# Rescheduling of the weight-block splitting across the prologue and the unrolled pipeline iterations of both layers

A Trainium2 kernel in raw Bass, reviewed for correctness before it was run.

## The reference

~~~python
import jax, jax.numpy as jnp
from jax import lax
import numpy as np
D_MODEL = 1024
BATCH = 1
SEQ = 2048
DEPTH = 2
HEAD_DIM = 64
NORM_EPS = 1e-6
GM_HEADS = 4
GM_WIDTH = GM_HEADS * HEAD_DIM
GM_CHUNK = 128
GLA_HEADS = 4
GLA_DV = HEAD_DIM
GLA_DK = HEAD_DIM // 2
GLA_WIDTH = GLA_HEADS * GLA_DV
GLA_KEY_WIDTH = GLA_HEADS * GLA_DK
GLA_GATE_RANK = 16
GLA_TAU = 16.0
GLA_CHUNK = 16
SWA_Q_HEADS = 8
SWA_KV_HEADS = 2
SWA_GROUP = SWA_Q_HEADS // SWA_KV_HEADS
SWA_WIDTH = SWA_Q_HEADS * HEAD_DIM
SWA_KV_WIDTH = SWA_KV_HEADS * HEAD_DIM
SWA_WINDOW = 128
SWA_BLOCK = 128
ROPE_THETA = 10000.0
D_MIX = GM_WIDTH + GLA_WIDTH + SWA_WIDTH
IN_SPLITS = (GM_WIDTH, GM_WIDTH, GM_WIDTH,
             GLA_KEY_WIDTH, GLA_KEY_WIDTH, GLA_WIDTH,
             GLA_GATE_RANK, GLA_WIDTH,
             SWA_WIDTH, SWA_KV_WIDTH, SWA_KV_WIDTH, SWA_WIDTH)
D_IN = 3 * GM_WIDTH + 2 * GLA_KEY_WIDTH + 2 * GLA_WIDTH + GLA_GATE_RANK + 2 * SWA_WIDTH + 2 * SWA_KV_WIDTH
kernel_name = "hybrid_sgu_gla_swa_sink_block"
def rms_norm(x, g):
    xf = x.astype(jnp.float32)
    y = xf * lax.rsqrt(jnp.mean(xf * xf, axis=-1, keepdims=True) + NORM_EPS)
    return (y * g.astype(jnp.float32)).astype(x.dtype)
def layer_norm(x, g, b):
    xf = x.astype(jnp.float32)
    mu = jnp.mean(xf, axis=-1, keepdims=True)
    xc = xf - mu
    y = xc * lax.rsqrt(jnp.mean(xc * xc, axis=-1, keepdims=True) + NORM_EPS)
    return (y * g.astype(jnp.float32) + b.astype(jnp.float32)).astype(x.dtype)
def rope(x, positions):
    d = x.shape[-1]
    half = d // 2
    inv_freq = jnp.power(ROPE_THETA, -jnp.arange(half, dtype=jnp.float32) * 2.0 / d)
    ang = positions.astype(jnp.float32)[..., None] * inv_freq
    cos = jnp.cos(ang)[:, :, None, :]
    sin = jnp.sin(ang)[:, :, None, :]
    xf = x.astype(jnp.float32)
    x1, x2 = xf[..., :half], xf[..., half:]
    return jnp.concatenate([x1 * cos - x2 * sin, x2 * cos + x1 * sin], axis=-1).astype(x.dtype)
def spatial_gating(u, v, ln_g, ln_b, ws, bs):
    b, s, _ = u.shape
    nc = s // GM_CHUNK
    v = layer_norm(v, ln_g, ln_b)
    vc = v.reshape(b, nc, GM_CHUNK, GM_HEADS, HEAD_DIM)
    causal = jnp.tril(jnp.ones((GM_CHUNK, GM_CHUNK), dtype=bool))
    w = jnp.where(causal[None], ws, 0.0).astype(vc.dtype)
    sv = jnp.einsum('htc,bnchd->bnthd', w, vc) + bs.T.astype(vc.dtype)[:, :, None]
    return u * sv.reshape(b, s, GM_WIDTH)
def gated_linear_attention(q, k, v, g_low, wg2, bg, norm_g):
    b, s, _ = q.shape
    nc, L = s // GLA_CHUNK, GLA_CHUNK
    f32 = jnp.float32
    q = q.astype(f32).reshape(b, nc, L, GLA_HEADS, GLA_DK) * (GLA_DK ** -0.5)
    k = k.astype(f32).reshape(b, nc, L, GLA_HEADS, GLA_DK)
    v = v.astype(f32).reshape(b, nc, L, GLA_HEADS, GLA_DV)
    logit = jnp.einsum('bsr,rc->bsc', g_low.astype(f32), wg2.astype(f32)) + bg.astype(f32)
    log_a = jax.nn.log_sigmoid(logit) / GLA_TAU
    G = jnp.cumsum(log_a.reshape(b, nc, L, GLA_HEADS, GLA_DK), axis=2)
    causal = jnp.tril(jnp.ones((L, L), dtype=bool))[:, :, None, None]
    diff = G[:, :, :, None] - G[:, :, None, :]
    decay = jnp.where(causal, jnp.exp(jnp.where(causal, diff, 0.0)), 0.0)
    attn = jnp.einsum('bnthk,bnshk,bntshk->bnhts', q, k, decay)
    o_intra = jnp.einsum('bnhts,bnshv->bnthv', attn, v)
    G_last = G[:, :, -1]
    k_dec = k * jnp.exp(G_last[:, :, None] - G)
    U = jnp.einsum('bnshk,bnshv->bnhkv', k_dec, v)
    chunk_decay = jnp.exp(G_last)
    def step(state, inp):
        a, u_n = inp
        return a[..., None] * state + u_n, state
    s0 = jnp.zeros((b, GLA_HEADS, GLA_DK, GLA_DV), f32)
    _, s_prev = lax.scan(step, s0, (jnp.moveaxis(chunk_decay, 1, 0), jnp.moveaxis(U, 1, 0)))
    s_prev = jnp.moveaxis(s_prev, 0, 1)
    o_inter = jnp.einsum('bnthk,bnhkv->bnthv', q * jnp.exp(G), s_prev)
    o = (o_intra + o_inter).reshape(b, s, GLA_HEADS, GLA_DV)
    o = rms_norm(o, norm_g)
    return o.reshape(b, s, GLA_WIDTH)
def sliding_window_attention(q, k, v, sinks, positions):
    b, s, _ = q.shape
    T = SWA_BLOCK
    nb = s // T
    q = rope(q.reshape(b, s, SWA_Q_HEADS, HEAD_DIM), positions)
    k = rope(k.reshape(b, s, SWA_KV_HEADS, HEAD_DIM), positions)
    v = v.reshape(b, s, SWA_KV_HEADS, HEAD_DIM)
    qb = q.reshape(b, nb, T, SWA_KV_HEADS, SWA_GROUP, HEAD_DIM)
    def band(t):
        tp = jnp.pad(t, ((0, 0), (T, 0), (0, 0), (0, 0))).reshape(b, nb + 1, T, SWA_KV_HEADS, HEAD_DIM)
        return jnp.concatenate([tp[:, :-1], tp[:, 1:]], axis=2)
    kb, vb = band(k), band(v)
    scores = jnp.einsum('bnqhgd,bnkhd->bnhgqk', qb, kb).astype(jnp.float32) * (HEAD_DIM ** -0.5)
    qpos = jnp.arange(nb)[:, None] * T + jnp.arange(T)[None, :]
    kpos = (jnp.arange(nb)[:, None] - 1) * T + jnp.arange(2 * T)[None, :]
    rel = qpos[:, :, None] - kpos[:, None, :]
    mask = (rel >= 0) & (rel < SWA_WINDOW) & (kpos[:, None, :] >= 0)
    scores = jnp.where(mask[None, :, None, None], scores, -jnp.inf)
    sink = jnp.broadcast_to(sinks.astype(jnp.float32).reshape(1, 1, SWA_KV_HEADS, SWA_GROUP, 1, 1),
                            scores.shape[:-1] + (1,))
    probs = jax.nn.softmax(jnp.concatenate([scores, sink], axis=-1), axis=-1)[..., :-1]
    out = jnp.einsum('bnhgqk,bnkhd->bnqhgd', probs.astype(vb.dtype), vb)
    return out.reshape(b, s, SWA_WIDTH)
def hybrid_layer(x, positions, pre_g, w_in, gm_ln_g, gm_ln_b, gm_ws, gm_bs,
                 gla_wg2, gla_bg, gla_norm_g, swa_sinks, w_out, post_g):
    h = rms_norm(x, pre_g)
    proj = jnp.einsum('bsd,dc->bsc', h, w_in)
    split_points = np.cumsum(IN_SPLITS)[:-1].tolist()
    (gm_u, gm_v, gm_z, gla_q, gla_k, gla_v, gla_glr, gla_z,
     swa_q, swa_k, swa_v, swa_z) = jnp.split(proj, split_points, axis=-1)
    y_a = spatial_gating(gm_u, gm_v, gm_ln_g, gm_ln_b, gm_ws, gm_bs) * jax.nn.silu(gm_z)
    y_b = gated_linear_attention(gla_q, gla_k, gla_v, gla_glr, gla_wg2, gla_bg,
                                 gla_norm_g).astype(x.dtype) * jax.nn.silu(gla_z)
    y_c = sliding_window_attention(swa_q, swa_k, swa_v, swa_sinks, positions) * jax.nn.silu(swa_z)
    y = jnp.einsum('bsc,cd->bsd', jnp.concatenate([y_a, y_b, y_c], axis=-1), w_out)
    return x + rms_norm(y, post_g)
def setup_inputs(seed: int = 0) -> dict:
    key = jax.random.key(seed)
    ks = jax.random.split(key, 16)
    f32 = jnp.float32
    x = jax.random.normal(ks[0], (BATCH, SEQ, D_MODEL), f32)
    positions = jnp.broadcast_to(jnp.arange(SEQ, dtype=jnp.int32)[None, :], (BATCH, SEQ))
    pre_g = 1.0 + 0.1 * jax.random.normal(ks[1], (DEPTH, D_MODEL), f32)
    w_in = jax.random.normal(ks[2], (DEPTH, D_MODEL, D_IN), f32) * (D_MODEL ** -0.5)
    gm_ln_g = 1.0 + 0.1 * jax.random.normal(ks[3], (DEPTH, GM_WIDTH), f32)
    gm_ln_b = 0.02 * jax.random.normal(ks[4], (DEPTH, GM_WIDTH), f32)
    gm_ws = jax.random.normal(ks[5], (DEPTH, GM_HEADS, GM_CHUNK, GM_CHUNK), f32) * (GM_CHUNK ** -0.5)
    gm_bs = 1.0 + 0.1 * jax.random.normal(ks[6], (DEPTH, GM_HEADS, GM_CHUNK), f32)
    gla_wg2 = jax.random.normal(ks[7], (DEPTH, GLA_GATE_RANK, GLA_KEY_WIDTH), f32) * (GLA_GATE_RANK ** -0.5)
    gla_bg = 0.1 * jax.random.normal(ks[8], (DEPTH, GLA_KEY_WIDTH), f32)
    gla_norm_g = 1.0 + 0.1 * jax.random.normal(ks[9], (DEPTH, GLA_DV), f32)
    swa_sinks = 0.5 * jax.random.normal(ks[10], (DEPTH, SWA_Q_HEADS), f32)
    w_out = jax.random.normal(ks[11], (DEPTH, D_MIX, D_MODEL), f32) * (D_MIX ** -0.5)
    post_g = 1.0 + 0.1 * jax.random.normal(ks[12], (DEPTH, D_MODEL), f32)
    return {"x": x, "positions": positions, "pre_g": pre_g, "w_in": w_in,
            "gm_ln_g": gm_ln_g, "gm_ln_b": gm_ln_b, "gm_ws": gm_ws, "gm_bs": gm_bs,
            "gla_wg2": gla_wg2, "gla_bg": gla_bg, "gla_norm_g": gla_norm_g,
            "swa_sinks": swa_sinks, "w_out": w_out, "post_g": post_g}
def reference(x, positions, pre_g, w_in, gm_ln_g, gm_ln_b, gm_ws, gm_bs,
              gla_wg2, gla_bg, gla_norm_g, swa_sinks, w_out, post_g):
    h = x
    for l in range(DEPTH):
        h = hybrid_layer(h, positions, pre_g[l], w_in[l], gm_ln_g[l], gm_ln_b[l], gm_ws[l], gm_bs[l],
                         gla_wg2[l], gla_bg[l], gla_norm_g[l], swa_sinks[l], w_out[l], post_g[l])
    return h
_drawn_inputs = setup_inputs
def setup_inputs(seed=0):
    import zlib
    import numpy as np
    out = dict(_drawn_inputs(seed))
    spreads = {}
    factors = {'gm_ln_b': 6.582, 'swa_sinks': 8.0}
    for name, (base, spread) in spreads.items():
        noise = np.random.default_rng([zlib.crc32(name.encode()), seed]).standard_normal(out[name].shape)
        drawn = base * np.exp(spread * noise) if base else spread * noise
        out[name] = __import__('jax').numpy.asarray(drawn.astype(out[name].dtype))
    for name, factor in factors.items():
        out[name] = (out[name] * factor).astype(out[name].dtype)
    return out
~~~

## The kernel before

This version passed the check below.

Parts that the change does not touch are left out, as marked.

~~~python
from contextlib import ExitStack
import numpy as np
import concourse.bass as bass
from concourse import mybir
F32 = mybir.dt.float32
F16 = mybir.dt.float16
I32 = mybir.dt.int32
U32 = mybir.dt.uint32
ALU = mybir.AluOpType
ACT = mybir.ActivationFunctionType
AX = mybir.AxisListType
ABSMAX = bass.bass_isa.ReduceOp.max
P = 128
D_MODEL, SEQ, DEPTH = 1024, 2048, 2
NT = SEQ // P
KC = D_MODEL // P
HEAD = 64
EPS = 1e-6
GM, GLA, SWA = 256, 256, 512
GH, GK = 4, 32
GATE_TAU = 16.0
NSUB, SUB = 4, 32
ROPE_THETA = 10000.0
C_U, C_V, C_Z = 0, 256, 512
C_GQ, C_GK, C_GV, C_GL, C_GZ = 768, 896, 1024, 1280, 1296
C_SQ, C_SK, C_SV, C_SZ = 1552, 2064, 2192, 2320
D_IN = 2832
RANK = C_GZ - C_GL
N_CHUNK = 6
CH = D_IN // N_CHUNK
WG = CH // 2
N_WIN = D_IN // WG
OG = 256
N_WOUT = D_MODEL // OG
RAW_W = max(WG, OG)
H_SCALE = 2.0 ** 10
TOP = 2.0 ** 14
NEG = -1.0e30
TINY = 1.0e-30
EXP_BITS = 0x7F800000
ROUND = 12582912.0
TWO_PI_HI, TWO_PI_LO = 6.28125, 0.0019353071795864769
PI_SAFE = 3.1415925
class Stage:
# ... lines 45 to 48 left out
    def count(self, n, step):
        return n * len(self.steps) + (self.steps.index(step) + 1)
def wait(engine, stage, n, step):
    if isinstance(n, int) and n < 0:
        return
    engine.wait_ge(stage.sem, stage.count(n, step))
def hybrid_trunk(nc, x, positions, pre_g, w_in, gm_ln_g, gm_ln_b, gm_ws, gm_bs, gla_wg2, gla_bg,
                 gla_norm_g, swa_sinks, w_out, post_g, inv_freq, out):
    with ExitStack() as ctx:
        def sb(name, shape, dt=F32):
            return ctx.enter_context(nc.sbuf_tensor(name, shape, dt))
        def bank(name):
            return ctx.enter_context(nc.psum_tensor(name, [P, 512], F32))
        def sem(name):
            return ctx.enter_context(nc.semaphore(name))
        rope_dram = nc.dram_tensor("rope_tables", (NT, P, HEAD), F32, kind="Internal").ap()
        columns = sb("columns", [P, 200])
        used = [0]
        def col(n, *shape):
            at = used[0]
            used[0] += n
            ap = columns[:, at:at + n]
            return ap if not shape else ap.rearrange("p (a b) -> p a b", a=shape[0])
        w_hi = sb("w_hi", [P, KC, D_IN], F16)
        w_lo = sb("w_lo", [P, KC, D_IN], F16)
# ... lines 74 to 80 left out
        wscale = col(2 * KC, 2)
        unscale_in = col(N_WIN)
        unscale_out = col(N_WOUT)
        preg = col(KC)
# ... lines 85 to 137 left out
        state = sb("state", [P, GLA])
        update = q_bd[:, 0:GLA]
        mix = sb("mix", [P, GLA])
        o_sum = col(GH)
# ... lines 142 to 156 left out
        PJ = [bank("PJ0"), bank("PJ1")]
        TR = [bank("TR0"), bank("TR1")]
        SC = [bank("SC0"), bank("SC1")]
        MX = bank("MX")
        GL = bank("GL")
# ... lines 162 to 167 left out
        def halves(ap, n):
            return ap.rearrange("p (n e d) -> p n e d", n=n, e=2)
        params = sem("params_loaded")
        preg_loaded = sem("preg_loaded")
# ... lines 172 to 184 left out
        gmw_t = sem("gm_weights_transposed")
        gmw_ready = sem("gm_weights_ready")
        preg_ready = sem("preg_ready")
        NB = N_WIN + N_WOUT
        v_m = Stage(sem("v_m"), "kmax gmul bmax")
        v_w = Stage(sem("v_w"), "guard bits recip unscale mult lo0 lo1 lo2 lo3")
        a_w = Stage(sem("a_w"), "hi0 hi1 hi2 hi3")
        p_w = Stage(sem("p_w"), "all")
        t_x = Stage(sem("t_x"), "x0 x1")
        a_x = Stage(sem("a_x"), "scale hi0 hi1")
        v_x = Stage(sem("v_x"), "stats aggr msq eps lo0 lo1")
        p_x = Stage(sem("p_x"), "pow")
        t_a = Stage(sem("t_a"), "c0 c1 c2 c3 c4 c5")
        a_a = Stage(sem("a_a"), "c0 c1 c2 c3 c4 c5")
        t_b = Stage(sem("t_b"), "gla gm logit ropeq ropek sc0 at kd sc1 o u pt0a pt0b pv0 pt1a pt1b pv1")
        a_b = Stage(sem("a_b"), "qk low gv vv silu_a silu_b silu_c abs exp ln qT kT kref qref decay kdec kdn"
                                " exp0 sq exp1 sink pt0 pt1 yscale")
        v_l = Stage(sem("v_l"), "stats aggr eps norm gain bias")
        p_l = Stage(sem("p_l"), "pow")
        v_b = Stage(sem("v_b"), "xc xs rq1 rq2 rk1 rk2 gate_u gate_g"
                                " min la cum refs refn sv ya kref qref qbd dlast qdec kdec am"
                                " mask0 max0 neg0 negm0 mask1 max1 neg1 negm1 sinkd um state ored oeps o1 yb"
                                " pt0 pt1 den recip att yc ymax yguard ybits yrecip yscale yun")
        p_b = Stage(sem("p_b"), "o_pow kcopy vcopy")
        t_c = Stage(sem("t_c"), "y0 y1 out0 out1")
        a_c = Stage(sem("a_c"), "hi0 hi1 ev0 ev1")
        v_c = Stage(sem("v_c"), "lo0 lo1 fac stats aggr msq eps post add")
        p_c = Stage(sem("p_c"), "pow")
        N_PARAMS = 7
        def layer_of(n, layer):
            return n // NT if isinstance(n, int) else layer
        def run_pipeline(engine, iteration):
            for layer in range(DEPTH):
                base, last = layer * NT, layer == DEPTH - 1
                first = 3 if layer == 0 else 2
                for i in range(first):
                    n = base + i
                    iteration(n, layer, a=True, b=n >= 1, c=n >= 2, x=True)
                with engine.Fori(first, NT - 1) as i:
                    iteration(i + base, layer, a=True, b=True, c=True, x=True)
                iteration(base + NT - 1, layer, a=True, b=True, c=True, x=not last)
            end = DEPTH * NT
            iteration(end, DEPTH - 1, a=False, b=True, c=True, x=False)
            iteration(end + 1, DEPTH - 1, a=False, b=False, c=True, x=False)
        SPLIT_LAST = {1: [0], 2: [1], 3: [2, 3], 4: [4], 5: [5]}
        SPLIT_FIRST = {1: [6], 2: [7], 3: [8, 9], 4: [10], 5: [11]}
        SPLIT_SECOND = {3: [12], 4: [13], 5: [14], 6: [15]}
        def blocks_at(n, hook):
            if not isinstance(n, int):
                return []
            layer, i = divmod(n, NT)
            if i == NT - 1 and layer + 1 < DEPTH:
                return [(layer + 1, b) for b in SPLIT_LAST.get(hook, [])]
            if i == 0 and 0 < layer < DEPTH:
                return [(layer, b) for b in SPLIT_FIRST.get(hook, [])]
            if i == 1 and layer < DEPTH:
                return [(layer, b) for b in SPLIT_SECOND.get(hook, [])]
            return []
        def before_aggregate(dve):
            dve.memset(unused[:], 0.0)
        block = ctx.enter_context(nc.Block())
        @block.sync
        def _(sp):
            def rows(t):
                return bass.ts(t, P)
            x_rows = x
            sp.dma_start(s_buf[:, 512:528].bitcast(I32), positions.rearrange("b (t p) -> p (b t)", p=P),
                         allow_slow_non_contiguous=True).then_inc(pos_loaded, 16)
            sp.dma_start(s_buf[:, 528:560], inv_freq.broadcast_to([P, HEAD // 2])).then_inc(pos_loaded, 16)
            sp.wait_ge(table_a, 2)
            sp.dma_start(rope_dram.rearrange("t p c -> p t c"),
                         pt[:].rearrange("p (t c) -> p t c", t=NT)).then_inc(rope_stored, 16)
            sp.wait_ge(rope_stored, 16)
            def load_block(layer, b):
                n = layer * NB + b
                wait(sp, v_w, n - 2, "lo3")
                wait(sp, a_w, n - 2, "hi3")
                w, src = ((WG, w_in[layer][:, b * WG:(b + 1) * WG]) if b < N_WIN else
                          (OG, w_out[layer][:, (b - N_WIN) * OG:(b - N_WIN + 1) * OG]))
                sp.dma_start(raw[:, n % 2, :, 0:w],
                             src.rearrange("(k p) c -> p k c", p=P)).then_inc(raw_loaded[n % 2], 16)
            def load_x(n, layer):
                wait(sp, t_x, n - 1, "x1")
                layer = layer_of(n, layer)
                t = n - layer * NT
                if layer:
                    sp.wait_ge(out_stored, 16 * (t + 1))
                sp.dma_start(xt[:], (out if layer else x_rows)[rows(t), :]).then_inc(x_loaded, 16)
            def load_preg(layer):
                wait(sp, v_w, layer * NB - 1, "mult")
                sp.dma_start(preg[:], pre_g[layer].rearrange("(k p) -> p k", p=P),
                             allow_slow_non_contiguous=True).then_inc(preg_loaded, 16)
            def load_params(layer):
                n = layer * NT - 1
                wait(sp, v_b, n, "sinkd")
                wait(sp, a_b, n, "abs")
                wait(sp, t_b, n, "logit")
                sp.dma_start(ln_g[:], gm_ln_g[layer:layer + 1].broadcast_to([P, GM])).then_inc(params, 16)
                sp.dma_start(ln_b[:], gm_ln_b[layer:layer + 1].broadcast_to([P, GM])).then_inc(params, 16)
                sp.dma_start(gm_bias[:], gm_bs[layer].rearrange("h t -> t h"),
                             allow_slow_non_contiguous=True).then_inc(params, 16)
                sp.dma_start(wg2[:], gla_wg2[layer]).then_inc(params, 16)
# ... lines 287 to 297 left out
            def iteration(n, layer, a, b, c, x):
                i = n % NT if isinstance(n, int) else None
                if x:
                    load_x(n + 1, layer)
                if b:
                    j = n - 1
                    t = j - layer_of(j, layer) * NT
                    wait(sp, v_b, j - 1, "xs")
                    sp.dma_start(rope[:], rope_dram[t] if isinstance(t, int) else
                                 rope_dram[bass.ds(t, 1)].rearrange("o p c -> (o p) c")).then_inc(rope_loaded, 16)
                if c:
                    k = n - 2
                    lk = layer_of(k, layer)
                    k_rows = rows(k - lk * NT)
                    wait(sp, v_c, k - 1, "add")
                    sp.dma_start(res[:], (out if lk else x_rows)[k_rows, :]).then_inc(res_loaded, 16)
                new_layer = i == NT - 1 and layer + 1 < DEPTH
                if new_layer:
                    load_preg(layer + 1)
                    load_block(layer + 1, 0)
                    load_block(layer + 1, 1)
                def blocks(*hooks):
                    for hook in hooks:
                        for l, blk in blocks_at(n, hook):
                            if blk not in (0, N_WIN, NB - 1):
                                load_block(l, blk + 1)
                            if blk == N_WIN - 1:
                                load_block(l, blk + 2)
                blocks(1, 2)
                if c:
                    wait(sp, v_c, k, "add")
                    sp.dma_start(out[k_rows, :], ot[:]).then_inc(out_stored, 16)
                if i == 0 and layer and n < NT * DEPTH:
                    load_params(layer)
                if i == 1 and layer and n < NT * DEPTH:
                    load_postg(layer)
                blocks(3)
                if i == 0 and layer and n < NT * DEPTH:
                    load_gm_weights(layer)
                blocks(4, 5, 6)
            load_preg(0)
            load_x(0, 0)
            load_block(0, 0)
            load_block(0, 1)
            load_params(0)
            load_gm_weights(0)
            load_postg(0)
            for b in range(2, N_WIN + 2):
                load_block(0, b)
            run_pipeline(sp, iteration)
            sp.wait_ge(out_stored, 16 * NT * DEPTH)
        @block.tensor
        def _(pe):
            pe.wait_ge(const_ready, 1)
            def transpose_x(n):
                wait(pe, a_x, n, "scale")
                for half in range(2):
                    for q in range(4):
                        k = 4 * half + q
                        mm = pe.transpose(TR[half][:, q * P:(q + 1) * P], xt[:, k * P:(k + 1) * P], ident[:])
                    mm.then_inc(t_x.sem, 1)
            def chunk(n, c):
                if c == 0:
                    wait(pe, a_x, n, "hi1")
                    wait(pe, v_x, n, "lo1")
                for k in range(KC):
                    for part, (h, w) in enumerate(((h_hi, w_hi), (h_hi, w_lo), (h_lo, w_hi))):
                        mm = pe.matmul(PJ[c % 2][:, 0:CH], h[:, k, :], w[:, k, c * CH:(c + 1) * CH],
                                       start=(k == 0 and part == 0), stop=(k == KC - 1 and part == 2))
                mm.then_inc(t_a.sem, 1)
            def out_half(n, half):
                for k in range(KC):
                    for part, (h, w) in enumerate(((y_hi, wo_hi), (y_hi, wo_lo), (y_lo, wo_hi))):
                        mm = pe.matmul(PJ[half][:, :], h[:, k, :], w[:, k, half * 512:(half + 1) * 512],
                                       start=(k == 0 and part == 0), stop=(k == KC - 1 and part == 2))
                mm.then_inc(t_c.sem, 1)
            def scores(half):
                for r in range(2 * half, 2 * half + 2):
                    for g in range(2):
                        rows = slice(g * HEAD, (g + 1) * HEAD)
                        mm = pe.matmul(SC[g][:, (r % 2) * 2 * P:(r % 2 + 1) * 2 * P], qT[rows, r, :], kT[rows, :, :],
                                       start=True, stop=True)
                mm.then_inc(t_b.sem, 1)
            def prob_transposes(half):
                for g in range(2):
                    for c in range(4):
                        r, blk = 2 * half + c // 2, c % 2
                        mm = pe.transpose(TR[g][:, c * P:(c + 1) * P], s4[:, g, r, blk * P:(blk + 1) * P], ident[:])
                    mm.then_inc(t_b.sem, 1)
            def attend(half):
                for g in range(2):
                    for r2 in range(2):
# ... lines 390 to 395 left out
            def iteration(n, layer, a, b, c, x):
# ... lines 397 to 402 left out
                    def wait_out_block(blk):
                        if isinstance(k, int) and k % NT == 0:
                            wait(pe, a_w, k // NT * NB + blk, "hi3")
                            wait(pe, v_w, k // NT * NB + blk, "lo3")
                    if i == 1 and a:
                        pe.wait_ge(gmw_loaded, 16 * (layer + 1))
                        wait(pe, v_x, n, "lo1")
# ... lines 410 to 473 left out
                    if c:
# ... lines 475 to 477 left out
                        if a:
                            wait(pe, a_a, n, "c0")
                        wait_out_block(N_WIN + 1)
                        out_half(k, 0)
                    if b:
# ... lines 483 to 487 left out
                    if c:
                        wait(pe, a_c, k - 1, "ev1")
                        if a:
                            wait(pe, a_a, n, "c1")
                        wait_out_block(N_WIN + 3)
                        out_half(k, 1)
                    if b:
# ... lines 495 to 554 left out
                        wait_block(11)
                        chunk(n, 5)
                    if x:
                        if b:
                            wait(pe, a_b, j, "pt1")
                            wait(pe, v_b, j, "pt1")
                        transpose_x(n + 1)
                    if b:
                        wait(pe, a_b, j, "pt1")
                        wait(pe, v_b, j, "pt1")
                        attend(1)
            run_pipeline(pe, iteration)
        @block.scalar
        def _(act):
            copy = ACT.Copy
            for half in range(2):
                act.wait_ge(table_v, 15)
                act.activation(pt[:].rearrange("p (t e d) -> p t e d", t=NT, e=2)[:, :, half, :],
                               s_buf[:, 1024 + 512 * half:1536 + 512 * half].rearrange("p (t d) -> p t d", t=NT),
                               ACT.Sin).then_inc(table_a, 1)
            def x_scale(n):
                wait(act, p_x, n, "pow")
                act.activation(xt[:], xt[:], copy, scale=x_r[:, 0:1]).then_inc(a_x.sem, 1)
            def x_hi(n):
                wait(act, t_a, n - 1, "c5")
                for half in range(2):
                    wait(act, t_x, n, f"x{half}")
                    act.activation(h_hi[:, 4 * half:4 * half + 4, :], TR[half][:].rearrange("p (k t) -> p k t", k=4),
                                   copy).then_inc(a_x.sem, 1)
            def split_hi(layer, b):
                n = layer * NB + b
                wait(act, v_w, n, "mult")
                if b < N_WIN:
                    wait(act, t_a, layer * NT - 1, f"c{b // 2}")
                else:
                    wait(act, t_c, layer * NT - 1, "out1")
                w, dst = (WG, w_hi[:, :, b * WG:(b + 1) * WG]) if b < N_WIN else \
                         (OG, wo_hi[:, :, (b - N_WIN) * OG:(b - N_WIN + 1) * OG])
                for k in range(KC):
                    mm = act.activation(dst[:, k, :], raw[:, n % 2, k, 0:w], copy, scale=wscale[:, n % 2, k:k + 1])
                    if k % 2:
                        mm.then_inc(a_w.sem, 1)
            x_scale(0)
            x_hi(0)
            for blk in range(N_WIN):
                split_hi(0, blk)
            def iteration(n, layer, a, b, c, x):
                    j, k = n - 1, n - 2
                    def splits(hook):
                        for l, blk in blocks_at(n, hook):
                            split_hi(l, blk)
                    def evac(chunk):
                        wait(act, t_a, n, f"c{chunk}")
                        for g in range(2 * chunk, 2 * chunk + 2):
                            mm = act.activation(pj[:, g * WG:(g + 1) * WG], PJ[chunk % 2][:, (g % 2) * WG:(g % 2 + 1) * WG],
                                                copy, scale=unscale_in[:, g:g + 1])
                        mm.then_inc(a_a.sem, 1)
                    def probs(half):
                        wait(act, v_b, j, f"negm{half}")
                        for g in range(2):
                            for r in range(2 * half, 2 * half + 2):
                                head = 4 * g + r
                                mm = act.activation(s4[:, g, r, :], s4[:, g, r, :], ACT.Exp,
                                                    bias=neg_max[:, head:head + 1],
                                                    accum_out=row_sum[:, head:head + 1])
                        mm.then_inc(a_b.sem, 1)
                    if b:
                        wait(act, t_b, j, "gla")
                        wait(act, v_b, j - 1, "kdec")
                        act.activation(g_qk[:], TR[0][:, 0:2 * P].rearrange("p (e t) -> p e t", e=2), copy).then_inc(a_b.sem, 1)
                        wait(act, t_b, j - 1, "logit")
                        act.activation(g_low[:], TR[0][0:RANK, 2 * P:3 * P], copy).then_inc(a_b.sem, 1)
                        wait(act, t_b, j - 1, "u")
                        act.activation(g_v[:], pj[:, C_GV:C_GV + GLA], copy).then_inc(a_b.sem, 1)
                        wait(act, t_b, j - 1, "pv1")
                        wait(act, p_b, j - 1, "vcopy")
                        act.activation(vv[:, 1, :], pj[:, C_SV:C_SV + P], copy).then_inc(a_b.sem, 1)
                    if c:
                        wait(act, t_b, k, "pv1")
                        for half in range(2):
                            wait(act, t_c, k, f"y{half}")
                            act.activation(y_hi[:, 4 * half:4 * half + 4, :],
                                           TR[1 - half][:].rearrange("p (k t) -> p k t", k=4), copy).then_inc(a_c.sem, 1)
                    if b:
                        wait(act, t_c, j - 1, "y1")
                        if not c:
                            wait(act, a_b, j - 1, "yscale")
                        act.activation(y[:, 0:GM], pj[:, C_Z:C_Z + GM], ACT.Silu).then_inc(a_b.sem, 1)
                        act.activation(y[:, GM:GM + GLA], pj[:, C_GZ:C_GZ + GLA], ACT.Silu).then_inc(a_b.sem, 1)
# ... lines 644 to 688 left out
                    if c:
                        wait(act, v_c, k, "fac")
                        wait(act, v_c, k - 1, "add")
                        if not (isinstance(k, int) and k == 0):
                            act.wait_ge(out_stored, k * 16)
                        for half in range(2):
# ... lines 695 to 744 left out
        def _(dve):
# ... lines 746 to 788 left out
            def split_max(layer, b):
                n = layer * NB + b
                w = WG if b < N_WIN else OG
                dve.wait_ge(raw_loaded[n % 2], 16 * (n // 2 + 1))
                wait(dve, v_m, n - 1, "bmax")
                dve.tensor_reduce(kmax[:], raw[:, n % 2, :, 0:w], AX.X, ALU.max,
                                  apply_absolute_value=True).then_inc(v_m.sem, 1)
                wait(dve, v_m, n, "kmax")
                if b < N_WIN:
                    dve.tensor_tensor(kmax[:], kmax[:], preg_abs[:], ALU.mult).then_inc(v_m.sem, 1)
                else:
                    dve.tensor_copy(kmax[:, 0:1], kmax[:, 0:1]).then_inc(v_m.sem, 1)
                wait(dve, v_m, n, "gmul")
                wait(dve, p_w, n - 2, "all")
                dve.tensor_reduce(bmax[:, n % 2:n % 2 + 1], kmax[:], AX.X, ALU.max).then_inc(v_m.sem, 1)
            def split_scale(layer, b):
                n = layer * NB + b
                power, inverse = wpow[:, 0:1], wpow[:, 1:2]
                wait(dve, v_w, n - 1, "mult")
                wait(dve, p_w, n, "all")
                dve.tensor_scalar(power, gmax[:, n % 2:n % 2 + 1], TINY, None, ALU.max).then_inc(v_w.sem, 1)
                wait(dve, v_w, n, "guard")
                dve.tensor_scalar(power.bitcast(U32), power.bitcast(U32), EXP_BITS, None, ALU.bitwise_and).then_inc(v_w.sem, 1)
                wait(dve, v_w, n, "bits")
                dve.reciprocal(inverse, power).then_inc(v_w.sem, 1)
                if b < N_WIN:
                    wait(dve, a_a, layer * NT - 1, f"c{b // 2}")
                    dve.tensor_scalar(unscale_in[:, b:b + 1], power, 1.0 / (TOP * H_SCALE), None,
                                      ALU.mult).then_inc(v_w.sem, 1)
                else:
                    wait(dve, v_c, layer * NT - 1, "fac")
                    dve.tensor_scalar(unscale_out[:, b - N_WIN:b - N_WIN + 1], power, 1.0 / TOP, None,
                                      ALU.mult).then_inc(v_w.sem, 1)
                wait(dve, v_w, n, "recip")
                gain = preg[:] if b < N_WIN else one[:, 0:1].broadcast_to([P, KC])
                dve.tensor_scalar(wscale[:, n % 2, :], gain, inverse, TOP, ALU.mult, ALU.mult).then_inc(v_w.sem, 1)
            def split_lo(layer, b):
                n = layer * NB + b
                w, hi, lo, at = (WG, w_hi, w_lo, b * WG) if b < N_WIN else (OG, wo_hi, wo_lo, (b - N_WIN) * OG)
                for k in range(KC):
                    if k % 2 == 0:
                        wait(dve, a_w, n, f"hi{k // 2}")
                    ins = dve.scalar_tensor_tensor(lo[:, k, at:at + w], raw[:, n % 2, k, 0:w], wscale[:, n % 2, k:k + 1],
                                                   hi[:, k, at:at + w], ALU.mult, ALU.subtract)
                    if k % 2:
                        ins.then_inc(v_w.sem, 1)
            def prepare_preg(layer):
                dve.wait_ge(preg_loaded, 16 * (layer + 1))
                dve.tensor_scalar(preg_abs[:], preg[:], -1.0, None, ALU.mult).then_inc(preg_ready, 1)
                dve.wait_ge(preg_ready, 2 * layer + 1)
                dve.tensor_tensor(preg_abs[:], preg_abs[:], preg[:], ALU.max).then_inc(preg_ready, 1)
                dve.wait_ge(preg_ready, 2 * layer + 2)
            prepare_preg(0)
            x_stats_of(0)
            x_lo(0)
            for blk in range(N_WIN):
                split_max(0, blk)
                split_scale(0, blk)
                split_lo(0, blk)
            def iteration(n, layer, a, b, c, x):
                    j, k = n - 1, n - 2
                    i = n % NT if isinstance(n, int) else None
                    def splits(hook):
                        for l, blk in blocks_at(n, hook):
                            if l and blk == 0:
                                prepare_preg(l)
                            if blk not in (0, N_WIN):
                                split_lo(l, blk - 1)
                            split_max(l, blk)
                            split_scale(l, blk)
                            if blk in (N_WIN - 1, NB - 1):
                                split_lo(l, blk)
                    def b_wait(step):
                        wait(dve, v_b, j, step)
                    def b_done(ins):
                        ins.then_inc(v_b.sem, 1)
                    def mask_max(half):
                        wait(dve, t_b, j, f"sc{half}")
                        first = isinstance(j, int) and j % NT == 0
                        r2 = slice(2 * half, 2 * half + 2)
                        for g in range(2):
                            ins = dve.tensor_tensor(s4[:, g, r2, :], SC[g][:].rearrange("p (r k) -> p r k", r=2),
                                                    band[:, 0 if first else 1, :].unsqueeze(1).broadcast_to([P, 2, 2 * P]),
                                                    ALU.add)
                        b_done(ins)
                        b_wait(f"mask{half}")
                        heads = [t[:].rearrange("p (g r) -> p g r", g=2)[:, :, r2] for t in (row_max, neg_max, sinks)]
                        wait(dve, v_b, j - 1, "sinkd")
                        b_done(dve.tensor_reduce(heads[0], s4[:, :, r2, :], AX.X, ALU.max))
                        b_wait(f"max{half}")
                        b_done(dve.tensor_tensor(heads[0], heads[0], heads[2], ALU.max))
                        b_wait(f"neg{half}")
                        b_done(dve.tensor_scalar(heads[1], heads[0], -1.0, None, ALU.mult))
                    if i == 1 and a:
                        dve.wait_ge(gmw_t, layer + 1)
                        wait(dve, t_b, layer * NT - 1, "gm")
                        dve.tensor_tensor(gm_wT[:], TR[0][:].rearrange("p (h t) -> p h t", h=GH),
                                          causal[:].unsqueeze(1).broadcast_to([P, GH, P]), ALU.mult).then_inc(gmw_ready, 1)
                    if b:
                        wait(dve, a_a, j, "c5")
                        dve.wait_ge(rope_loaded, 16 * (j + 1))
                        wait(dve, t_b, j - 1, "pt1b")
                        wait(dve, v_b, j - 1, "yc")
# ... lines 892 to 905 left out
                    if c:
# ... lines 907 to 912 left out
                        wait(dve, a_c, k - 1, "ev1")
                        if isinstance(k, int) and k % NT == 0:
                            wait(dve, v_w, k // NT * NB + NB - 1, "lo3")
                        dve.tensor_scalar(fac[:], unscale_out[:], y_unscale[:, 0:1], None, ALU.mult).then_inc(v_c.sem, 1)
# ... lines 917 to 1021 left out
                    if b:
                        wait(dve, a_b, j, "sq")
                        b_done(dve.tensor_tensor(update.rearrange("p (h d) -> p h d", h=GH),
                                                 MX[:, GLA:2 * GLA].rearrange("p (h d) -> p h d", h=GH),
                                                 head_mask[:].unsqueeze(2).broadcast_to([P, GH, HEAD]), ALU.mult))
                        b_wait("um")
                        b_done(dve.scalar_tensor_tensor(state[:], state[:], tile_decay[:, 0:1], update, ALU.mult, ALU.add))
                        wait(dve, a_b, j, "sq")
                        b_done(dve.tensor_reduce(o_sum[:], mix4, AX.X, ALU.add))
# ... lines 1031 to 1070 left out
                        b_wait("yrecip")
                        b_done(dve.tensor_scalar(y_scale[:], y_scale[:], TOP, None, ALU.mult))
                        wait(dve, v_c, j - 1, "fac")
                        b_done(dve.tensor_scalar(y_unscale[:], y_max[:], 1.0 / TOP, None, ALU.mult))
                    splits(6)
            run_pipeline(dve, iteration)
        @block.gpsimd
        def _(pool):
            own = sem("pool_constants")
            pool.memset(ident[:], 0.0)
            pool.memset(causal[:], 1.0)
            pool.memset(pool_one[:], 1.0)
            pool.memset(band[:], 0.0)
            pool.memset(head_mask[:], 1.0)
            pool.memset(k_ref[:], 0.0)
            pool.memset(neg_half[:], -0.5).then_inc(own, 1)
            pool.wait_ge(own, 1)
            pool.affine_select(out=ident[:], in_=ident[:], compare_op=ALU.not_equal, fill=1.0, base=0,
                               pattern=[[-1, P]], channel_multiplier=1)
            pool.affine_select(out=causal[:], in_=causal[:], compare_op=ALU.is_ge, fill=0.0, base=0,
                               pattern=[[1, P]], channel_multiplier=-1)
            for v in range(2):
                pool.affine_select(out=band[:, v, P:], in_=band[:, v, P:], compare_op=ALU.is_ge, fill=NEG, base=0,
                                   pattern=[[-1, P]], channel_multiplier=1)
            pool.affine_select(out=band[:, 1, 0:P], in_=band[:, 1, 0:P], compare_op=ALU.is_gt, fill=NEG, base=0,
                               pattern=[[1, P]], channel_multiplier=-1)
            pool.memset(band[:, 0, 0:P], NEG)
            pool.affine_select(out=head_mask[:], in_=head_mask[:], compare_op=ALU.is_ge, fill=0.0, base=0,
                               pattern=[[-GK, GH]], channel_multiplier=1).then_inc(own, 1)
            pool.wait_ge(own, 2)
            pool.affine_select(out=head_mask[:], in_=head_mask[:], compare_op=ALU.is_ge, fill=0.0, base=GK - 1,
                               pattern=[[GK, GH]], channel_multiplier=-1).then_inc(const_ready, 1)
            pool.wait_ge(const_ready, 1)
            def x_pow(n):
                wait(pool, v_x, n, "eps")
                wait(pool, a_x, n - 1, "scale")
                pool.tensor_tensor(x_r[:], x_mv[:, 0:1], neg_half[:, 0:1], ALU.pow).then_inc(p_x.sem, 1)
            def block_max(layer, b):
                n = layer * NB + b
                wait(pool, v_m, n, "bmax")
                wait(pool, v_w, n - 2, "guard")
                side = slice(n % 2, n % 2 + 1)
                pool.partition_all_reduce(gmax[:, side], bmax[:, side], P, ABSMAX).then_inc(p_w.sem, 1)
            x_pow(0)
            for blk in range(N_WIN):
                block_max(0, blk)
            def iteration(n, layer, a, b, c, x):
                j, k = n - 1, n - 2
                i = n % NT if isinstance(n, int) else None
                def splits(hook):
                    for l, blk in blocks_at(n, hook):
                        block_max(l, blk)
                if i == 1 and a:
                    wait(pool, t_b, j - 1, "pv1")
                    wait(pool, p_b, j - 1, "vcopy")
                    wait(pool, v_b, j - 1, "state")
                    pool.memset(kT[:, 0, :], 0.0)
                    pool.memset(vv[:, 0, :], 0.0)
                    pool.memset(state[:], 0.0).then_inc(layer_state, 1)
                splits(1)
                splits(2)
                if c:
                    wait(pool, v_c, k, "eps")
                    wait(pool, v_c, k - 1, "post")
                    pool.tensor_tensor(out_r[:], o_mv[:, 0:1], neg_half[:, 0:1], ALU.pow).then_inc(p_c.sem, 1)
                if a:
                    wait(pool, v_l, n, "eps")
                    wait(pool, v_l, n - 1, "norm")
                    pool.tensor_tensor(v_r[:], v_mv[:, 1:2], neg_half[:, 0:1], ALU.pow).then_inc(p_l.sem, 1)
                splits(3)
                if b:
                    wait(pool, v_b, j, "oeps")
                    pool.tensor_tensor(o_r[:], o_sum[:], neg_half[:], ALU.pow).then_inc(p_b.sem, 1)
                    wait(pool, t_b, j, "sc1")
                    pool.tensor_tensor(kT[:, 0, :], kT[:, 1, :], pool_one[:, 0:1].broadcast_to([P, P]),
                                       ALU.mult).then_inc(p_b.sem, 1)
                splits(4)
                if x:
                    x_pow(n + 1)
                splits(5)
                if b:
                    wait(pool, t_b, j, "pv1")
                    pool.tensor_tensor(vv[:, 0, :], vv[:, 1, :], pool_one[:, 0:1].broadcast_to([P, P]),
                                       ALU.mult).then_inc(p_b.sem, 1)
                splits(6)
            run_pipeline(pool, iteration)
_INS = ["x", "positions", "pre_g", "w_in", "gm_ln_g", "gm_ln_b", "gm_ws", "gm_bs", "gla_wg2", "gla_bg",
        "gla_norm_g", "swa_sinks", "w_out", "post_g"]
def kernel(**inputs):
# ... lines 1160 to 1165 left out
    aps = [nc.dram_tensor("in_" + n, a.shape, mybir.dt.from_np(a.dtype), kind="ExternalInput").ap()
           for n, a in arrays.items()]
    out = nc.dram_tensor("out_y", (SEQ, D_MODEL), F32, kind="ExternalOutput").ap()
    hybrid_trunk(nc, *aps, out)
    r = _run(nc, [{"in_" + n: a for n, a in arrays.items()}], core_ids=[0])
    return r.results[0]["out_y"].reshape(1, SEQ, D_MODEL)
~~~

## The change

The prologue used to split all twelve `w_in` blocks of layer 0 into fp16 high and low parts before the pipeline started. This version splits only the first `N_FIRST = 6` there and spreads the remaining blocks over hooks of the first iterations, so that layer 0's matmuls start earlier. One table `SPLITS`, keyed by (layer, tile), replaces the three per-phase tables, and the later layer's last blocks are spread a little further. The prologue on VectorE also adopts the deferred order, in which the low part of a block is computed when the next block begins.

~~~diff
--- before.py
+++ after.py
@@ -225,22 +225,21 @@
                 iteration(base + NT - 1, layer, a=True, b=True, c=True, x=not last)
             end = DEPTH * NT
             iteration(end, DEPTH - 1, a=False, b=True, c=True, x=False)
             iteration(end + 1, DEPTH - 1, a=False, b=False, c=True, x=False)
-        SPLIT_LAST = {1: [0], 2: [1], 3: [2, 3], 4: [4], 5: [5]}
-        SPLIT_FIRST = {1: [6], 2: [7], 3: [8, 9], 4: [10], 5: [11]}
-        SPLIT_SECOND = {3: [12], 4: [13], 5: [14], 6: [15]}
+        N_FIRST = 6
+        SPLITS = {(0, 0): {1: [6], 2: [7], 3: [8, 9], 4: [10, 11], 6: [12]},
+                  (0, 1): {1: [13], 3: [14], 6: [15]}}
+        for l in range(1, DEPTH):
+            SPLITS.update({(l - 1, NT - 1): {1: [0], 2: [1], 3: [2, 3], 4: [4], 5: [5]},
+                           (l, 0): {1: [6], 2: [7], 3: [8, 9], 4: [10], 5: [11]},
+                           (l, 1): {3: [12], 4: [13], 6: [14]},
+                           (l, 2): {1: [15]}})
         def blocks_at(n, hook):
             if not isinstance(n, int):
                 return []
             layer, i = divmod(n, NT)
-            if i == NT - 1 and layer + 1 < DEPTH:
-                return [(layer + 1, b) for b in SPLIT_LAST.get(hook, [])]
-            if i == 0 and 0 < layer < DEPTH:
-                return [(layer, b) for b in SPLIT_FIRST.get(hook, [])]
-            if i == 1 and layer < DEPTH:
-                return [(layer, b) for b in SPLIT_SECOND.get(hook, [])]
-            return []
+            return [(layer + (i == NT - 1), b) for b in SPLITS.get((layer, i), {}).get(hook, [])]
         def before_aggregate(dve):
             dve.memset(unused[:], 0.0)
         block = ctx.enter_context(nc.Block())
         @block.sync
@@ -341,9 +340,9 @@
             load_block(0, 1)
             load_params(0)
             load_gm_weights(0)
             load_postg(0)
-            for b in range(2, N_WIN + 2):
+            for b in range(2, N_FIRST + 1):
                 load_block(0, b)
             run_pipeline(sp, iteration)
             sp.wait_ge(out_stored, 16 * NT * DEPTH)
         @block.tensor
@@ -595,9 +594,9 @@
                     if k % 2:
                         mm.then_inc(a_w.sem, 1)
             x_scale(0)
             x_hi(0)
-            for blk in range(N_WIN):
+            for blk in range(N_FIRST):
                 split_hi(0, blk)
             def iteration(n, layer, a, b, c, x):
                     j, k = n - 1, n - 2
                     def splits(hook):
@@ -840,12 +839,13 @@
                 dve.wait_ge(preg_ready, 2 * layer + 2)
             prepare_preg(0)
             x_stats_of(0)
             x_lo(0)
-            for blk in range(N_WIN):
+            for blk in range(N_FIRST):
+                if blk:
+                    split_lo(0, blk - 1)
                 split_max(0, blk)
                 split_scale(0, blk)
-                split_lo(0, blk)
             def iteration(n, layer, a, b, c, x):
                     j, k = n - 1, n - 2
                     i = n % NT if isinstance(n, int) else None
                     def splits(hook):
@@ -1111,9 +1111,9 @@
                 wait(pool, v_w, n - 2, "guard")
                 side = slice(n % 2, n % 2 + 1)
                 pool.partition_all_reduce(gmax[:, side], bmax[:, side], P, ABSMAX).then_inc(p_w.sem, 1)
             x_pow(0)
-            for blk in range(N_WIN):
+            for blk in range(N_FIRST):
                 block_max(0, blk)
             def iteration(n, layer, a, b, c, x):
                 j, k = n - 1, n - 2
                 i = n % NT if isinstance(n, int) else None
~~~

## The check

The check is the build for the chip, then a run in the instruction-level simulator with its race detector on. The run must end, and the outputs must be finite and agree with the reference within bounds. The ways it can end:

A. it passes
B. a data race: two accesses to the same memory (SBUF, PSUM or DRAM) that nothing orders, a PSUM bank conflict among them
C. a semaphore race: a wait that different increments can meet, or an increment or clear that is not ordered with a wait and can change what the wait sees
D. deadlock or hang: instructions wait on each other for ever, whether the build finds the cycle, the simulator stops, or the run times out
E. NaN or inf turns up in an output or on the way
F. wrong values: finite, but they differ from the reference by more than the check allows
G. a read of memory that was never written or still holds another tile's data, or an access out of bounds
H. the build refuses the kernel: no space, an operand or instruction that the hardware rules do not allow, or a check of the builder such as low-precision accumulation
I. the chip stops the program with an error

## The review, before the run

Constants: `WG` = 236, `N_WIN` = 12, `N_WOUT` = 4, `NB` = 16, `NT` = 16. Each layer must split blocks 0 to 15, and blocks 12 to 15 are `w_out` in 256-column pieces.

**Which table entries are reached (least trust).** `blocks_at` still begins with `if not isinstance(n, int): return []`, so a hook fires only in an unrolled iteration. `run_pipeline` is unchanged: `first = 3 if layer == 0 else 2`.
- Layer 0 unrolls n = 0, 1, 2 and 15. Its keys (0,0), (0,1) and (0,15) are all integer iterations.
- Layer 1 unrolls n = 16, 17 and 31. Tile 2 is n = 18, the first trip of `engine.Fori(first, NT - 1)`, where n is a runtime value.
- The new key `(l, 2): {1: [15]}` is therefore never served on any engine. The old table put block 15 at tile 1, hook 6, which was unrolled.

**Consequence for layer 1.**
- `split_max`, `split_scale`, `split_hi` and `block_max` never run for block 15.
- `split_lo(l, blk - 1)` for block 14 runs only when block 15 is visited, so it is lost too.
- `wo_hi` and `wo_lo` columns 768:1024 and `unscale_out[:, 3]` keep layer 0's values. Columns 512:768 pair layer 1's high part with layer 0's low part.
- `out_half(k, 1)` then uses `w_out[0]` for the last 256 output columns throughout layer 1. The stale weights and the stale scale agree with each other, so the result is finite. After the post-norm the error in those columns is of order one.

**Does anything hang on the missing block?**
- `wait_out_block` and VectorE's wait on `NB - 1, "lo3"` are guarded by `isinstance(k, int) and k % NT == 0`. For layer 1, k = 16 falls at n = 18, so neither wait is emitted.
- `load_preg` waits on block 15 of the previous layer only, and layer 0 finishes its block 15 at n = 1.
- SP still issues `load_block(1, 15)` from block 14's hook. It waits for block 13's `lo3`, which hook 6 of n = 17 supplies, and its `hi3`, which hook 4 of n = 17 supplies. The loaded bytes are simply never consumed.
- No visible wait needs the missing increments.

**Layer 0 schedule.**
- Coverage is 0–5 in the prologue, 6–12 at n = 0 and 13–15 at n = 1, so it is complete.
- Loads: the prologue issues 0 to 6. Hooks for 6–10 load 7–11, block 11 loads 12 and 13, block 13 loads 14, and block 14 loads 15. Each block is loaded once.
- `load_block` n waits for `lo3` of n − 2. Load 6 needs `lo` of 4, done at prologue block 5. Load 7 needs `lo` of 5, done at block 6. Load 13 needs `lo` of 11, which block 11 does itself. This closes.
- `v_w` counts nine steps per block in order. The prologue order `split_lo(0, blk - 1)`, max, scale keeps that order, and block 6 picks up `lo` of 5.
- PE reads `w_hi` and `w_lo` behind `wait_block`, and reads `wo` at k = 0 behind `wait_out_block`. Blocks 13 and 15 are both complete by the end of n = 1.

**Races in layer 1.** Block 13's `lo` moves to hook 6 of n = 17. PE's `out_half(16, 0)` consumes `y_lo`, which VectorE writes at n = 18, after that hook in its own queue. ScalarE's `split_hi` of block 14 likewise precedes `y_hi` and `evac(0)` of n = 18. Rewriting `wo` is guarded by the `t_c ... "out1"` wait.

**Other points.**
- Hooks 1 and 2 now run with b or c false. Pool's calls and VectorE's `splits(6)` are unconditional. The remaining ScalarE and VectorE hook sites are not visible, which leaves a small hang risk.
- Uninitialised reads: none found. The stale `wo` regions were written by layer 0.
- Shapes, dtypes and allocations are unchanged, so the build has nothing new to refuse.

Chances: A 3%, B 2%, C 1%, D 4%, E 1%, F 87%, G 1%, H 1%, I 0%.

Forecast: F.

## The result

The version gave wrong values.

~~~text
output 0 (1, 2048, 1024): relative error 4.129e-01 (under 2e-2 is asked for); farthest at (0, 201, 971): 2.6801183223724365 for -5.173626899719238
~~~

## The repair

A later version passed the same check. Against the failing version:

~~~diff
--- before.py
+++ after.py
@@ -226,20 +226,19 @@
             end = DEPTH * NT
             iteration(end, DEPTH - 1, a=False, b=True, c=True, x=False)
             iteration(end + 1, DEPTH - 1, a=False, b=False, c=True, x=False)
         N_FIRST = 6
         SPLITS = {(0, 0): {1: [6], 2: [7], 3: [8, 9], 4: [10, 11], 6: [12]},
                   (0, 1): {1: [13], 3: [14], 6: [15]}}
         for l in range(1, DEPTH):
             SPLITS.update({(l - 1, NT - 1): {1: [0], 2: [1], 3: [2, 3], 4: [4], 5: [5]},
                            (l, 0): {1: [6], 2: [7], 3: [8, 9], 4: [10], 5: [11]},
-                           (l, 1): {3: [12], 4: [13], 6: [14]},
-                           (l, 2): {1: [15]}})
+                           (l, 1): {3: [12], 4: [13], 5: [14], 6: [15]}})
         def blocks_at(n, hook):
             if not isinstance(n, int):
                 return []
             layer, i = divmod(n, NT)
             return [(layer + (i == NT - 1), b) for b in SPLITS.get((layer, i), {}).get(hook, [])]
         def before_aggregate(dve):
             dve.memset(unused[:], 0.0)
         block = ctx.enter_context(nc.Block())
         @block.sync
~~~

## Why

The fault is the table entry `(l, 2): {1: [15]}`. It schedules layer 1's last `w_out` block at tile 2, an iteration in which no hook can fire. `blocks_at` begins with `if not isinstance(n, int):` and `return []`, so blocks are served only where `n` is a Python integer. `run_pipeline` sets `first = 3 if layer == 0 else 2`. Layer 0 therefore unrolls n = 0, 1, 2 and 15, and layer 1 unrolls n = 16, 17 and 31. Tile 2 of layer 1 is n = 18, the first trip of `with engine.Fori(first, NT - 1) as i:`, where `n` is `i + base` with a loop value. The key (1, 2) is never looked up.

For block 15 of layer 1 nothing is emitted on VectorE, ScalarE or GpSimd: no `split_max`, `split_scale`, `split_hi` or `block_max`. Block 14's low part is also lost, because it is computed as `split_lo(l, blk - 1)` when block 15 is visited. SP still loads block 15 from block 14's hook, but nobody reads it.

Each `w_out` block covers `OG` = 256 columns, so block 15 is columns 768 to 1023. There `wo_hi`, `wo_lo` and `unscale_out[:, 3]` keep layer 0's contents, which agree with each other. In layer 1, `out_half(k, 1)` thus projects those columns with layer 0's weights, giving finite, normally sized, unrelated values. Columns 512 to 767 pair a new high part with an old low part, a far smaller error.

The message fits. Column 971 lies in block 15. A rough estimate agrees too. Suppose the input and each post-normed layer output have variance near 1, that stale and right values are independent, and that the reported relative error is a ratio of root-mean-square sizes. The error variance is then about 2 on a quarter of the columns, against an output variance of about 3. That gives sqrt(0.25 × 2 / 3) ≈ 0.41, and the tool reports 4.129e-01.

Nothing hung because `wait_out_block` and VectorE's wait on `NB - 1, "lo3"` are guarded by `isinstance(k, int) and k % NT == 0`. For layer 1 the first tile is k = 16, consumed at n = 18, where `k` is not an integer, so no wait in the code shown asks for the missing increments.

The repair has two halves. It deletes the `(l, 2)` entry, which was never served, and it makes the (l, 1) entry `{3: [12], 4: [13], 5: [14], 6: [15]}`. Block 15 is now visited at n = 17, which is unrolled. That visit runs block 14's low part first, and then block 15's own low part through `if blk in (N_WIN - 1, NB - 1)`. This is the placement of the earlier passing `SPLIT_SECOND`, and it cures the fault rather than hiding it. Moving block 14 from hook 6 to hook 5 frees hook 6 for block 15.

`N_FIRST`, the layer 0 entries and the reordered prologue are unchanged in the version that passed, so they did not cause this failure. Raising `first` to 3 for layer 1 would have the key looked up, but it would also emit VectorE's wait on `NB - 1, "lo3"` for k = 16, ahead of that hook in its own queue, so alone it would hang; that was not run. Only the worst element is printed, so the confinement of large errors to columns 768 to 1023 is read from the code.

## On a chip

A chip should give the same kind of wrong output, and nothing in the fault itself would raise an error. No chip run is shown; this rests on the code: the instructions that split block 15 are never emitted, so layer 1 uses layer 0's weights for the last 256 output columns wherever the program runs.

## The review in hindsight

The review was right. The deciding step was to set the new keys against the integer iterations of `run_pipeline`: "Tile 2 is n = 18, the first trip of `engine.Fori(first, NT - 1)`, where n is a runtime value." From there it followed the missing visit to block 15 and to block 14's low part. It also predicted stale but self-consistent weights in the last 256 columns, where the reported column 971 lies.

It made the rival outcome, a hang, unlikely by showing that the visible waits on block 15 are guarded by `isinstance(k, int)` and so are not emitted for k = 16. That is what separated wrong values from a deadlock. The layer 0 schedule it cleared stayed unchanged in the version that passed.

## What to carry to other kernels

When work is attached to loop iterations through a table, list the iterations that are actually unrolled and check that every key is one of them; a helper that returns an empty list for every other iteration drops the rest silently. Check which deferred work hangs on a visit as well: here one lost visit also lost the previous block's low part. Do not count on a hang to expose missing producer work when the consumer's waits sit behind the same "is it an integer" guard, since then the old buffer contents are used without complaint.
